# A change to a kernel

A Trainium2 kernel in raw Bass. Each change is traced through the code before it is run; then its result is given, and at the end why.

## The inputs

From the reference program:

~~~python
D_MODEL = 1024
BATCH = 1
SEQ = 2048
DEPTH = 1
DEC_BATCH = 8
DEC_SEQ = 8
PAST_LEN = 16384
PAGE_SIZE = 128
PLE_DIM = 256
MIX_WIDTH = D_MODEL
POOL_WIDTH = MIX_WIDTH // 2
POOL_WINDOWS = (2, 4, 8, 16)
POOL_GROUPS = len(POOL_WINDOWS)
POOL_GROUP_DIM = POOL_WIDTH // POOL_GROUPS
POOL_BUF = max(POOL_WINDOWS) - 1
GLA_VDIM = MIX_WIDTH - POOL_WIDTH
GLA_HEADS = 4
GLA_HEAD_V = GLA_VDIM // GLA_HEADS
GLA_KDIM = GLA_VDIM // 2
GLA_HEAD_K = GLA_KDIM // GLA_HEADS
GLA_GATE_RANK = 16
GLA_GATE_NORMALIZER = 16.0
GLA_CHUNK = 64
D_FF = 2816
CONV_W = 3
CONV_BUF = CONV_W - 1
EPS = 1e-6
SPLIT_IDX = (
    POOL_WIDTH,
    POOL_WIDTH + GLA_KDIM,
    POOL_WIDTH + 2 * GLA_KDIM,
    POOL_WIDTH + 2 * GLA_KDIM + GLA_VDIM,
    POOL_WIDTH + 2 * GLA_KDIM + GLA_VDIM + GLA_GATE_RANK,
)
IN_PROJ_DIM = SPLIT_IDX[-1] + GLA_VDIM
kernel_name = "pool_gla_hybrid_decode_step"
_drawn_inputs = setup_inputs
def setup_inputs(seed: int = 0) -> dict:
    key = jax.random.key(seed)
    ks = list(jax.random.split(key, 32))
    ctr = [0]
    def nrm(shape, scale):
        kk = ks[ctr[0]]
        ctr[0] += 1
        return jax.random.normal(kk, shape, jnp.float32) * scale
    def gain(shape):
        return 1.0 + nrm(shape, 0.02)
    Ld = (DEPTH,)
    return {
        "x_prompt": nrm((BATCH, SEQ, D_MODEL), 1.0),
        "x_sample": nrm((DEC_BATCH, DEC_SEQ, D_MODEL), 1.0),
        "state_pool": nrm(Ld + (DEC_BATCH, POOL_BUF, POOL_WIDTH), 1.0),
        "state_gla": nrm(Ld + (DEC_BATCH, GLA_HEADS, GLA_HEAD_K, GLA_HEAD_V), 1.0),
        "state_conv": nrm(Ld + (DEC_BATCH, CONV_BUF, D_FF), 1.0),
        "p_prompt": nrm(Ld + (BATCH, SEQ, PLE_DIM), 1.0),
        "p_sample": nrm(Ld + (DEC_BATCH, DEC_SEQ, PLE_DIM), 1.0),
        "g_pre_mix": gain(Ld + (D_MODEL,)),
        "w_in": nrm(Ld + (D_MODEL, IN_PROJ_DIM), D_MODEL ** -0.5),
        "w_gk2": nrm(Ld + (GLA_GATE_RANK, GLA_KDIM), GLA_GATE_RANK ** -0.5),
        "b_gk2": nrm(Ld + (GLA_KDIM,), 0.02),
        "w_pool": nrm(Ld + (POOL_GROUPS, POOL_GROUP_DIM, POOL_GROUP_DIM), POOL_GROUP_DIM ** -0.5),
        "pool_scale": gain(Ld + (POOL_WIDTH,)),
        "gla_norm": gain(Ld + (GLA_HEAD_V,)),
        "w_o": nrm(Ld + (MIX_WIDTH, D_MODEL), MIX_WIDTH ** -0.5),
        "g_post_mix": gain(Ld + (D_MODEL,)),
        "g_pre_ffn": gain(Ld + (D_MODEL,)),
        "w_up": nrm(Ld + (D_MODEL, 2 * D_FF), D_MODEL ** -0.5),
        "w_conv": nrm(Ld + (CONV_W, D_FF), CONV_W ** -0.5),
        "b_conv": nrm(Ld + (D_FF,), 0.02),
        "w_down": nrm(Ld + (D_FF, D_MODEL), D_FF ** -0.5),
        "g_post_ffn": gain(Ld + (D_MODEL,)),
        "w_ple": nrm(Ld + (PLE_DIM, D_MODEL), PLE_DIM ** -0.5),
        "w_ple_gate": nrm(Ld + (D_MODEL, D_MODEL), D_MODEL ** -0.5),
    }
def setup_inputs(seed=0):
    import zlib
    import numpy as np
    out = dict(_drawn_inputs(seed))
    spreads = {}
    factors = {'b_gk2': 6.265,
     'pool_scale': 4.401,
     'gla_norm': 6.177,
     'g_post_mix': 3.602,
     'g_pre_ffn': 2.809,
     'b_conv': 5.246,
     'g_post_ffn': 4.94}
    for name, (base, spread) in spreads.items():
        noise = np.random.default_rng([zlib.crc32(name.encode()), seed]).standard_normal(out[name].shape)
        drawn = base * np.exp(spread * noise) if base else spread * noise
        out[name] = __import__('jax').numpy.asarray(drawn.astype(out[name].dtype))
    for name, factor in factors.items():
        out[name] = (out[name] * factor).astype(out[name].dtype)
    return out
~~~

## The kernel

This version passes the check below. Parts that the changes do not touch are left out, as marked.

~~~python
from contextlib import ExitStack
import itertools
import concourse.bass as bass
from concourse import mybir
F32 = mybir.dt.float32
F32R = mybir.dt.float32r
U8 = mybir.dt.uint8
ALU = mybir.AluOpType
ACT = mybir.ActivationFunctionType
P = 128
D = 1024
KD = D // P
# ... lines 13 to 18 left out
FF = 2816
NF = FF // P
# ... lines 21 to 24 left out
LEVELS = (64, 32, 16, 8, 4, 2, 1)
TILES = ((0, 256, NS), (256, 384, 0), (640, 384, 0), (1024, 384, 0), (1408, 384, 0), (1792, 256, 0))
NT = len(TILES)
LAST = NT - 1
TM = 384
# ... lines 30 to 35 left out
DOWN_PARTS = ((0, 8), (8, 7), (15, 7))
SLOTS = 4
GBANKS = 3
# ... lines 39 to 41 left out
Y_PIECES = (((0, 3), (3, 6), (6, 8)), ((0, 4), (4, 7), (7, 8)))
# ... lines 43 to 49 left out
def plan():
    units, outs, ticks = [], [], []
    def ple(t, s):
# ... lines 53 to 94 left out
    t, kind, m = unit
    return t == LAST and (kind == "in" and m % 2 == 1 or kind == "gate" and m >= 3)
UNITS, OUTS, TICKS = plan()
# ... lines 98 to 109 left out
class Signal:
    def __init__(self, sem, counts, step=1):
        self.sem, self.step, self.seen = sem, step, 0
        self.first = [sum(counts[:t]) for t in range(len(counts) + 1)]
    def did(self, instruction, t, j=0):
        assert self.seen == self.first[t] + j, (self.seen, self.first, t, j)
        self.seen += 1
        instruction.then_inc(self.sem, self.step)
# ... lines 118 to 121 left out
    def at(self, t, j=0):
        assert t >= 0
        return self.sem, (self.first[t] + j + 1) * self.step
# ... lines 125 to 127 left out
    def did(self, instruction):
        self.n += 1
        instruction.then_inc(self.sem, 1)
    def now(self):
        return self.sem, self.n
def hybrid_layer(nc, x_feat, p_feat, z_feat, g_feat, state_gla, packed,
# ... lines 134 to 136 left out
    with ctx:
        base = [nc.sbuf_base + 31 & ~31]
        top = nc.sbuf_usable_end
        def region(words):
            o = base[0]
            base[0] += (4 * words + 31) // 32 * 32
            assert base[0] <= top, (base[0], top)
            return o
        def at(name, shape, offset, dtype=F32):
            return nc.alloc_sbuf_tensor_at(name, shape, dtype, offset=offset)
        def own(name, shape, dtype=F32):
            n = mybir.dt.size(dtype)
            for s in shape[1:]:
                n *= s
            return at(name, shape, region((n + 3) // 4), dtype)
# ... lines 152 to 167 left out
        of_seq = own("of_seq", [NS, NSEQ])
        of_head = own("of_head", [P, 2])
        first_rows = own("first_rows", [P, P])
        pair_rows = own("pair_rows", [P, P], F32R)
        second_row = own("second_row", [P, 1])
        eps = own("eps", [P, 1])
        const = own("const", [P, C_ALL])
        edge = own("edge", [P, POOLG, 16])
        z_past = own("z_past", [P, POOLG, 16])
        g_past = own("g_past", [P, 2, NF])
        g_state = own("g_state", [P, NSEQ, 2, NF])
        g_tail = own("g_tail", [P, NSEQ, 2, NF])
        S = own("S", [P, 4, 2, P])
        gains = const[:, C_GAINS:C_GAINS + 32].rearrange("p (m k) -> p m k", k=KD)
        taps = const[:, C_TAPS:C_TAPS + 3 * NF].rearrange("p (m k) -> p m k", k=NF)
        bias_conv = const[:, C_BCONV:C_BCONV + NF]
# ... lines 184 to 189 left out
        slot_at = [region(KD * P) for _ in range(SLOTS)]
        stage = [at(f"stage{s}", [P, KD, P], slot_at[s]) for s in range(SLOTS)]
        w_lo = [at(f"w_lo{s}", [P, KD, P], slot_at[s], F32R) for s in range(SLOTS)]
        hi_at = [region(KD * P) for _ in range(SLOTS)]
        w_hi = [at(f"w_hi{s}", [P, KD, P], hi_at[s], F32R) for s in range(SLOTS)]
        w_whole = [at(f"w_whole{s}", [P, KD, P], hi_at[s]) for s in range(SLOTS)]
# ... lines 196 to 208 stand in the diff
        xg_lo = mixer.put("xg_lo", [P, KD, TM], F32R)
        kT = mixer.put("kT", [P, 2, TM])
        qT = mixer.put("qT", [P, 2, TM])
# ... lines 212 to 224 left out
        after = Space(opnd_at, 2 * 2 * TM + 2 * 2 * CM * 64)
        win = [after.put(f"win{g}", [P, ZM]) for g in range(POOLG)]
        ple = at("ple", [P, 4, TM], v_at)
# ... lines 228 to 231 left out
        first = Space(xg_at, 2 * KD * TM)
        kd_m = first.put("kd_m", [NS, NSEQ, 2 * P])
        z_in = first.put("z_in", [P, NSEQ * HIST * POOLG])
        z_state = first.put("z_state", [P, NSEQ * HIST * POOLG])
        A_s = first.put("A_s", [NS, 2, 2, NS])
        down_at = region(KD * TM)
        ffn_out = at("ffn_out", [P, KD, TM], down_at)
# ... lines 239 to 242 left out
        yf = [conv.put(f"yf{n}", [P, TM]) for n in range(2)]
# ... lines 244 to 263 left out
        sq = at("sq", [P, 2, TM], sq_at)
# ... lines 265 to 270 left out
        total = own("total", [P, TM])
# ... lines 272 to 277 left out
        G = [ctx.enter_context(nc.psum_tensor(f"G{n}", [P, 512], F32)) for n in range(GBANKS)]
        X = [ctx.enter_context(nc.psum_tensor(f"X{n}", [P, 512], F32)) for n in range(8 - GBANKS)]
        def sem(name):
            return ctx.enter_context(nc.semaphore(name))
        def signal(name, counts=1, step=1):
            return Signal(sem(name), [counts] * NT if isinstance(counts, int) else counts, step)
        per_chunk = [chunks(t) for t in range(NT)]
        built, const_loaded, tables_loaded = sem("built"), sem("const_loaded"), sem("tables_loaded")
        landed = [sem(f"landed{s}") for s in range(SLOTS)]
        kept = [sem(f"kept{s}") for s in range(SLOTS)]
        hi_made, lo_made, ticks = sem("hi_made"), sem("lo_made"), sem("ticks")
        emptied = [sem(f"emptied{b}") for b in range(GBANKS)]
# ... lines 290 to 299 left out
        gk_abs_read, gk_logged, gk_min_made = signal("gk_abs_read"), signal("gk_logged"), signal("gk_min_made")
        cum_made = signal("cum_made", 2)
        qk_made, diag_made, diag_taken = signal("qk_made"), signal("diag_made"), signal("diag_taken")
        gap_made, decayed, operands = signal("gap_made", 7), signal("decayed", 7), signal("operands", 7)
        scored, taken = signal("scored", 7), signal("taken", 7)
        opnd_cleared = signal("opnd_cleared", 4)
        kd_gap_made, kd_decayed, cum_decayed = signal("kd_gap_made"), signal("kd_decayed"), signal("cum_decayed")
        kd_made, qb_made, kd_turned, kd_copied = signal("kd_made"), signal("qb_made"), signal("kd_turned"), signal("kd_copied")
        state_summed, state_made = signal("state_summed", per_chunk), signal("state_made", per_chunk)
        chunk_out, chunk_copied = signal("chunk_out", per_chunk), signal("chunk_copied", per_chunk)
# ... lines 310 to 312 left out
        out_squared, heads_summed, heads_rooted = signal("out_squared"), signal("heads_summed"), signal("heads_rooted")
        heads_spread = signal("heads_spread")
        rms_high_made, rms_rows_made = signal("rms_high_made", [0, 0] + [1] * (LAST - 1)), signal("rms_rows_made", [0, 0] + [1] * (LAST - 1))
        head_scaled, heads_gated = signal("head_scaled", HEADS), signal("heads_gated")
        pool_scaled, folds_made = sem("pool_scaled"), sem("folds_made")
        pool_hi_made, pool_lo_made = signal("pool_hi_made", POOLG), signal("pool_lo_made", POOLG)
        head_hi_made, head_lo_made = signal("head_hi_made", HEADS), signal("head_lo_made", HEADS)
        windows_made, z_saved = signal("windows_made", POOLG), signal("z_saved")
        u_made = signal("u_made", POOLG)
        o_squared, o_added, o_summed, o_rooted = signal("o_squared", KD), signal("o_added", KD - 1), signal("o_summed"), signal("o_rooted")
        mixed_made, x_mixed = signal("mixed_made", KD), signal("x_mixed", KD)
        f_hi_made, f_lo_made = signal("f_hi_made", KD), signal("f_lo_made", KD)
        f_squared, f_added, f_summed, f_rooted = signal("f_squared", KD), signal("f_added", [0] + [KD - 1] * LAST), signal("f_summed", [0] + [1] * LAST), signal("f_rooted")
        first_f_taken = sem("first_f_taken")
        past_put, past_saved = signal("past_put", NF), signal("past_saved", NF)
# ... lines 328 to 333 stand in the diff
        xg_hi_made, xg_lo_made = signal("xg_hi_made", KD), signal("xg_lo_made", KD)
        p_hi_made, p_lo_made = signal("p_hi_made"), signal("p_lo_made")
        gated, y_added = signal("gated", KD), signal("y_added", KD)
        def width(t):
            return TILES[t][1] + TILES[t][2]
# ... lines 339 to 359 left out
        def out_bank(name):
            n = OUT_NO[name]
            return n % GBANKS, n // GBANKS
        def evacuated(name):
            bank, before = out_bank(name)
            return emptied[bank], before + 1
# ... lines 366 to 378 left out
        def tick(name):
            return ticks, TICK_NO[name] + 1
# ... lines 381 to 389 left out
        def _(sp):
# ... lines 391 to 398 left out
            def keep_los(n):
                for k in range(keep_next[0], n + 1):
                    if FOLDED[k]:
                        sp.wait_ge(hi_made, HIS_MADE[k])
                        sp.dma_start(kept_hi[UNITS[k][2]], exact(w_hi[k % SLOTS][:, :, :])).then_inc(kept[k % SLOTS], 16)
                    if KEEP_LO[k]:
                        sp.wait_ge(lo_made, LOS_MADE[k])
                        sp.dma_start(kept_lo[KEPT_NO[UNITS[k][1:]]], exact(w_lo[k % SLOTS][:, :, :])).then_inc(
                            kept[k % SLOTS], 16)
                keep_next[0] = n + 1
            def load_unit(n):
                unit = UNITS[n]
                if n >= SLOTS:
                    keep_los(n - SLOTS + 1)
                    sp.wait_ge(*end_tick(UNITS[n - SLOTS]))
                    if KEEP_LO[n - SLOTS]:
                        sp.wait_ge(*keeping(n - SLOTS))
                if LOADS_BOTH[n]:
                    s = n % SLOTS
                    sp.dma_start(exact(w_hi[s][:, :, :]), kept_hi[unit[2]]).then_inc(landed[s], 16)
                    sp.dma_start(exact(w_lo[s][:, :, :]), kept_lo[KEPT_NO[unit[1:]]]).then_inc(landed[s], 16)
                    return
                if LOADS_LO[n]:
                    s = n % SLOTS
                    sp.dma_start(w_whole[s][:, :, :], source(unit)).then_inc(landed[s], 16)
                    sp.dma_start(exact(w_lo[s][:, :, :]), kept_lo[KEPT_NO[unit[1:]]]).then_inc(landed[s], 16)
# ... lines 425 to 428 left out
                sp.dma_start(dst, source(unit)).then_inc(landed[n % SLOTS], 16)
# ... lines 430 to 433 left out
            def store_y(t, a):
                first, last = Y_PIECES[t == LAST][a]
# ... lines 436 to 454 left out
            for n in range(SLOTS, len(UNITS)):
# ... lines 456 to 479 left out
                if (kind, m) == ("down", 10) and t == 0:
                    sp.wait_ge(*past_saved.at(0, NF - 1))
                    sp.dma_start(conv_sample[:, :, :, :], g_tail[:, :, :, :]).then_inc(others_stored, 16)
                if (kind, m) == ("down", 16) and t == LAST:
# ... lines 484 to 490 left out
                    sp.wait_ge(*past_saved.at(LAST, NF - 1))
# ... lines 492 to 499 left out
        def _(pool):
# ... lines 501 to 551 left out
            for t in range(NT):
                np_, zw = prompt(t), 16 + prompt(t) + (24 * NSEQ if small(t) else 0)
                if t:
                    pool.wait_ge(*tick((t - 1, "down", 3 * KD - 1)))
# ... lines 556 to 568 left out
                for g, w in enumerate(WINDOWS):
                    pool.wait_ge(*evacuated((t, "in", 8 + g)))
# ... lines 571 to 591 left out
                for f in range(NF):
# ... lines 593 to 596 left out
                    else:
                        pool.wait_ge(*f_lo_made.at(t, KD - 1))
                        if t:
                            pool.wait_ge(*past_saved.at(t - 1, NF - 1))
# ... lines 601 to 606 left out
                    pool.wait_ge(*evacuated((t, "up", 2 * f)))
# ... lines 608 to 612 left out
        def _(act):
# ... lines 614 to 619 left out
            def one_hi(n):
                if n < len(UNITS) and FOLDED[n]:
# ... lines 622 to 624 left out
                    act.wait_ge(folds_made, UNITS[n][2] + 1)
                    act.activation(w_hi[s][:, 0:POOLG, :].rearrange("p k c -> p (k c)"), X[fold_bank(n)][:, :],
                                   ACT.Copy).then_inc(hi_made, 1)
                elif n < len(UNITS) and not NATIVE[n] and not LOADS_BOTH[n]:
# ... lines 629 to 631 left out
                    act.activation(w_hi[s][:, 0:parts, :], whole[:, 0:parts, :], ACT.Copy).then_inc(hi_made, 1)
# ... lines 633 to 637 left out
            def square(src, ring, start, t, m, squared, added):
                if m >= 3:
                    act.wait_ge(*added.at(t, m - 3))
                out = ring[:, m % 2, :] if m else start
                squared.did(act.activation(out[:, 0:width(t)], src[:, 0:width(t)], ACT.Square), t, m)
# ... lines 643 to 681 left out
            def evacuate_in(t, m):
# ... lines 683 to 686 left out
                b, _n = out_bank((t, "in", m))
                w, np_ = width(t), prompt(t)
                act.wait_ge(*tick((t, "in", m)))
# ... lines 690 to 700 left out
                last.then_inc(emptied[b], 1)
# ... lines 702 to 712 left out
            def copy_v(t, c):
                b, _n = out_bank((t, "v", c))
                rows = P if c < chunks(t) else NS
                act.wait_ge(*tick((t, "v", c)))
                act.activation(v_tok[0:rows, c, :], G[b][0:rows, :], ACT.Copy).then_inc(emptied[b], 1)
# ... lines 718 to 725 left out
            def copy_out(t, c):
                first = 0 if c % 2 else 3
# ... lines 728 to 746 left out
            def pool_split(t, g):
                act.wait_ge(*u_made.at(t, g))
                act.wait_ge(*tick((t, "in", 15)))
                last = act.activation(h_hi[:, g, 0:prompt(t)], win[g][:, 16:16 + prompt(t)], ACT.Copy)
                if small(t):
                    last = act.activation(h_hi[:, g, prompt(t):width(t)].rearrange("p (s t) -> p s t", t=SLEN),
                                          of_samples(win[g], t)[:, :, 16:24], ACT.Copy)
# ... lines 754 to 757 left out
            def head_split(t, h):
                act.wait_ge(*head_scaled.at(t, h))
                head_hi_made.did(act.activation(h_hi[:, 4 + h, 0:width(t)], outT[:, h, 0:width(t)], ACT.Copy), t, h)
            def evacuate_o(t, m):
                b, _n = out_bank((t, "o", m))
                act.wait_ge(*tick((t, "o", m)))
                square(G[b], sq, total, t, m, o_squared, o_added)
                act.activation(mixed[:, m, 0:width(t)], G[b][:, 0:width(t)], ACT.Copy).then_inc(emptied[b], 1)
# ... lines 766 to 768 left out
            def f_split(t, m):
                w = width(t)
                act.wait_ge(*x_mixed.at(t, m))
                f_hi_made.did(act.activation(h_hi[:, m, 0:w], xr[t % 2][:, m, 0:w], ACT.Copy, scale=gains[:, 2, m:m + 1]), t, m)
            def f_square(t, m):
                square(xr[t % 2][:, m, :], sq, total, t, m, f_squared, f_added)
# ... lines 775 to 787 stand in the diff
                    last = act.activation(c[:, np_:w].rearrange("p (s t) -> p s t", t=SLEN), xs[:, :, 2:10],
                                          ACT.Identity, scale=tap, bias=bias)
                tap2_made.did(last, t, f)
                if f == 0:
                    act.preload_act_table(ACT.Gelu_apprx_tanh)
# ... lines 793 to 799 stand in the diff
                y_hi_made.did(act.activation(y_hi[:, f, 0:width(t)], yf[f % 2][:, 0:width(t)], ACT.Copy), t, f)
            def evacuate_down(t, m):
                b, _n = out_bank((t, "down", m))
                act.wait_ge(*tick((t, "down", 3 * m + 2)))
# ... lines 804 to 811 stand in the diff
            def x_split(t, m):
                act.wait_ge(*x_done.at(t, m))
# ... lines 814 to 820 stand in the diff
                act.wait_ge(*tick((t, "ple", m)))
                if t < LAST and 4 <= m < KD - 1:
                    act.wait_ge(*gated.at(t, m - 4))
                act.activation(ple_block(t, m)[:, 0:width(t)], G[b][:, 0:width(t)], ACT.Copy).then_inc(emptied[b], 1)
            def evacuate_gate(t, m):
                b, _n = out_bank((t, "gate", m))
                act.wait_ge(*tick((t, "gate", m)))
                if m >= 2:
                    act.wait_ge(*y_added.at(t, m - 2))
                act.activation(sig[:, m % 2, 0:width(t)], G[b][:, 0:width(t)], ACT.Sigmoid).then_inc(emptied[b], 1)
            def finish(n):
                t, kind, m = UNITS[n]
                if kind == "in":
                    evacuate_in(t, m)
                elif kind == "o":
# ... lines 836 to 841 stand in the diff
            for m in range(KD):
                square_x(0, m)
            act.wait_ge(built, 4)
            root_x(0)
# ... lines 846 to 852 left out
            for n, (t, kind, m) in enumerate(UNITS):
# ... lines 854 to 859 left out
                rounds_last = kind == "ple" or (kind, m) == ("gate", 0) and t < LAST or (kind, m, t) == ("o", 0, 0)
# ... lines 861 to 917 left out
                if (kind, m) == ("ple", 1) and t < LAST:
# ... lines 919 to 927 left out
                if kind == "up":
                    f = m // 2
                    if m == 0:
                        if t == 0:
                            root_o(t)
                            make_hi(n + 3)
                            for k in range(KD):
                                f_split(t, k)
                                first_square(xr[0][:, k, :], sq, total, k, f_squared, first_f_taken)
                        else:
                            act.preload_act_table_set(LN_EXP)
                        root_f(t)
                    if m % 2:
# ... lines 941 to 946 stand in the diff
                        act.preload_act_table_set(LN_EXP)
                    if t < LAST:
                        if 1 <= m <= KD:
# ... lines 950 to 961 left out
                    elif m == 2:
                        p_split(t)
                if t == LAST and kind == "ple":
# ... lines 965 to 977 left out
        def _(dve):
# ... lines 979 to 1011 left out
            def add_d(t, m):
                add_square(t, m, total, sq, d_squared, d_added)
# ... lines 1014 to 1068 left out
            def make_qk(t):
                w = width(t)
                for m in range(4):
                    dve.wait_ge(*evacuated((t, "in", m)))
# ... lines 1073 to 1159 left out
            def make_u(t, g):
# ... lines 1161 to 1163 left out
                first = 16
                if t == 0:
                    chain(dve.tensor_tensor(x[:, 16:32], x[:, 16:32], edge[:, g, :], ALU.mult))
                    dve.tensor_tensor(x[:, 16:32], x[:, 16:32], z[:, 16:32], ALU.subtract)
                    first = 32
# ... lines 1169 to 1174 left out
            def scale_pool_rows():
                dve.wait_ge(tables_loaded, 16)
                dve.tensor_tensor(w_pool, w_pool, scale_pool.unsqueeze(2).broadcast_to([P, POOLG, P]),
                                  ALU.mult).then_inc(pool_scaled, 1)
# ... lines 1179 to 1188 left out
            def gate_heads(t):
                w = width(t)
                dve.wait_ge(*out_squared.at(t))
                for h in range(HEADS):
                    dve.wait_ge(*evacuated((t, "in", 12 + h)))
# ... lines 1194 to 1233 left out
            def gate_scale(t, f):
                x, np_, w = gx[f % 2], prompt(t), width(t)
                b, _n = out_bank((t, "up", 2 * f))
                dve.wait_ge(*tick((t, "up", 2 * f)))
# ... lines 1238 to 1243 left out
                last = dve.tensor_tensor(x[:, 2:2 + np_], G[b][:, 0:np_], rms_up[:, 0:np_], ALU.mult)
                if small(t):
                    xs = x[:, 2 + np_:2 + np_ + 10 * NSEQ].rearrange("p (s t) -> p s t", t=10)
                    last = dve.tensor_tensor(xs[:, :, 2:10], G[b][:, np_:w].rearrange("p (s t) -> p s t", t=SLEN),
                                             rms_up[:, np_:w].rearrange("p (s t) -> p s t", t=SLEN), ALU.mult)
                last.then_inc(emptied[b], 1)
            def add_taps(t, f):
                x, c, np_, w = gx[f % 2], cg[f % 2], prompt(t), width(t)
                for k in (1, 0):
                    dve.wait_ge(*(tap2_made if k else tap1_made).at(t, f))
                    tap = taps[:, k, f:f + 1]
                    last = dve.scalar_tensor_tensor(c[:, 0:np_], x[:, k:k + np_], tap, c[:, 0:np_], ALU.mult, ALU.add)
                    if small(t):
                        xs = x[:, 2 + np_:2 + np_ + 10 * NSEQ].rearrange("p (s t) -> p s t", t=10)[:, :, k:k + SLEN]
                        cs = c[:, np_:w].rearrange("p (s t) -> p s t", t=SLEN)
                        last = dve.scalar_tensor_tensor(cs, xs, tap, cs, ALU.mult, ALU.add)
                    (tap1_made if k else tap0_made).did(last, t, f)
            def gate_up(t, f):
                c, w = cg[f % 2], width(t)
                b, _n = out_bank((t, "up", 2 * f + 1))
                dve.wait_ge(*gelu_made.at(t, f))
# ... lines 1265 to 1275 stand in the diff
                w = width(t)
                x = ffn_out[:, m, 0:w]
                dve.wait_ge(*d_rooted.at(t))
                ffn_made.did(dve.scalar_tensor_tensor(x, x, gains[:, 3, m:m + 1], rms[:, 0:w], ALU.mult, ALU.mult), t, m)
            def add_ffn(t, m):
                x = xr[t % 2][:, m, 0:width(t)]
                dve.wait_ge(*ffn_made.at(t, m))
                x_done.did(dve.tensor_tensor(x, x, ffn_out[:, m, 0:width(t)], ALU.add), t, m)
            def add_two_ffn(t, m):
                x, two = xr[t % 2][:, m:m + 2, 0:width(t)], slice(m, m + 2)
                dve.wait_ge(*ffn_made.at(t, m + 1))
                x_done.did_two(dve.tensor_tensor(x, x, ffn_out[:, two, 0:width(t)], ALU.add), t, m)
# ... lines 1288 to 1303 left out
            def gate(t, m):
                w = width(t)
                x = sig[:, m % 2, 0:w]
                dve.wait_ge(*evacuated((t, "gate", m)))
# ... lines 1308 to 1322 left out
            for n, (t, kind, m) in enumerate(UNITS):
# ... lines 1324 to 1397 left out
                if kind == "up":
# ... lines 1399 to 1419 left out
                    elif m:
                        gate_up(t, f - 1)
                if kind == "down":
                    if m == 0:
# ... lines 1424 to 1430 stand in the diff
                            add_x(t + 1, m - 1)
                        if m == 9:
                            low_of_x(t + 1)
                        if m in (11, 12):
# ... lines 1435 to 1442 left out
                        if m in (16, 17, 18):
                            h_rest(t + 1, 2 * m - 30)
                            h_rest(t + 1, 2 * m - 29)
                    elif m == 2:
# ... lines 1447 to 1452 stand in the diff
                        for k in range(2):
                            norm_ffn(t, k)
                            add_ffn(t, k)
                        for k in range(2, KD, 2):
# ... lines 1457 to 1465 left out
        def _(pe):
            readers = [()] * (8 - GBANKS)
            def take(bank, *read):
                for r in readers[bank]:
                    pe.wait_ge(*r)
# ... lines 1471 to 1476 stand in the diff
                w = width(t)
                pe.matmul(ps[:, 0:w], l_hi, r_hi[:, 0:w], start=start, stop=False)
                pe.matmul(ps[:, 0:w], l_lo, r_hi[:, 0:w], start=False, stop=False)
                return pe.matmul(ps[:, 0:w], l_hi, r_lo[:, 0:w], start=False, stop=stop)
            def open_bank(name):
                bank, before = out_bank(name)
                if before:
                    pe.wait_ge(emptied[bank], before)
                return G[bank]
# ... lines 1486 to 1511 left out
            def scores(t, n):
                nc_, np_ = chunks(t), prompt(t)
                first, keys = 2 * (n % 2), P - LEVELS[n] if LEVELS[n] >= 16 else P
# ... lines 1515 to 1555 left out
            def sum_state(t, c):
                take(c, state_made.at(t, c))
                pe.wait_ge(*kd_copied.at(t))
                pe.wait_ge(*evacuated((t, "v", c)))
# ... lines 1560 to 1564 left out
            def out_chunk(t, c):
                first = 0 if c % 2 else 3
                for b in range(2):
                    take(first + b, chunk_copied.at(t, c))
                pe.wait_ge(*evacuated((t, "v", c)))
# ... lines 1570 to 1587 left out
            def out_small(d):
                np_ = prompt(0)
                if d == 0:
                    for b in range(2):
                        take(3 + b, (small_copied, 1))
                    pe.wait_ge(*evacuated((0, "v", chunks(0))))
# ... lines 1594 to 1661 left out
            def sum_f(t):
                take(3, f_rooted.at(t))
                pe.wait_ge(*f_added.at(t, KD - 2))
                f_summed.did(ones_sum(X[3], total, t), t)
            def sum_d(t):
                take(4, d_rooted.at(t))
                pe.wait_ge(*d_added.at(t, KD - 2))
                d_summed.did(ones_sum(X[4], total, t), t)
            def halves_ready(n):
                if NATIVE[n]:
                    pe.wait_ge(*landing(n))
                elif LOADS_BOTH[n]:
                    pe.wait_ge(*landing(n))
                elif LOADS_LO[n]:
                    pe.wait_ge(hi_made, HIS_MADE[n])
                else:
                    pe.wait_ge(lo_made, LOS_MADE[n])
            def whole_unit(n, hi, lo, ready=None):
                t, kind, m = UNITS[n]
                s = n % SLOTS
                halves_ready(n)
                ps = open_bank((t, kind, m))
                for k in range(KD):
                    if kind == "o" and FOLDED[n + 2] and k == (KD - 1 if m == 2 else 2):
                        fold(n + 2)
                    if ready:
                        pe.wait_ge(*ready(t, k))
# ... lines 1689 to 1694 stand in the diff
                for _ in range(count):
                    pe.matmul(ps[:, 0:P], ones[:, :], ones[:, :], start=True, stop=True)
            def units_by_block(first, count, hi, lo, ready, lag=0, meanwhile=None, warm=0):
                t = UNITS[first][0]
                banks = [G[out_bank(UNITS[n])[0]] for n in range(first, first + count)]
                open_bank(UNITS[first])
                keep_warm(banks[0], warm)
                for step in range(KD + lag):
# ... lines 1703 to 1706 left out
                    for n, ps in enumerate(banks):
                        s = (first + n) % SLOTS
                        k = step - lag if n == count - 1 else step
                        if k == 0:
                            open_bank(UNITS[first + n])
                            halves_ready(first + n)
                        if 0 <= k < KD:
                            last = product(ps, t, w_hi[s][:, k, :], w_lo[s][:, k, :], hi[:, k, :], lo[:, k, :],
                                           k == 0, k == KD - 1)
                            if k == KD - 1:
                                last.then_inc(ticks, 1)
            def values(n, banks):
                t, kind, m = UNITS[n]
                s = n % SLOTS
                hi, lo = (w[s].rearrange("p (k c) d -> p k (c d)", k=2) for w in (w_hi, w_lo))
                halves_ready(n)
                for c in range(pieces(t)):
# ... lines 1724 to 1726 left out
                    ps = banks[c][0:some.stop - some.start, :]
# ... lines 1728 to 1731 left out
                    if m == 7:
                        last.then_inc(ticks, 1)
                if m < 7:
                    last.then_inc(ticks, 1)
            def native_by_block(first, count, operand, ready):
                t = UNITS[first][0]
                for k in range(KD):
                    pe.wait_ge(*ready.at(t, k))
                    for n in range(first, first + count):
                        if k == 0:
                            open_bank(UNITS[n])
                            halves_ready(n)
                        ps = G[out_bank(UNITS[n])[0]][:, 0:width(t)]
                        last = pe.matmul(ps, stage[n % SLOTS][:, k, :], operand[:, k, 0:width(t)],
                                         start=k == 0, stop=k == KD - 1)
                        if k == KD - 1:
                            last.then_inc(ticks, 1)
            def ple_out(n, q):
                t, kind, half = UNITS[n]
                s = n % SLOTS
                if q == 0:
                    halves_ready(n)
                    pe.wait_ge(*p_lo_made.at(t))
                ps = open_bank((t, "ple", 4 * half + q))
                for k in range(2):
                    last = product(ps, t, w_hi[s][:, 4 * k + q, :], w_lo[s][:, 4 * k + q, :], p_hi[:, k, :], p_lo[:, k, :],
                                   k == 0, k == 1)
                last.then_inc(ticks, 1)
            def down_part(n):
                t, kind, m = UNITS[n]
                s = n % SLOTS
                first, parts = DOWN_PARTS[m % 3]
                halves_ready(n)
                name = (t, "down", m // 3)
                ps = G[out_bank(name)[0]] if m % 3 else open_bank(name)
# ... lines 1767 to 1774 stand in the diff
            pe.wait_ge(built, 3)
            sum_x(0)
            units_by_block(0, 2, h_hi, h_lo, h_lo_made.at, 2, warm=20)
# ... lines 1778 to 1781 left out
            for n, (t, kind, m) in enumerate(UNITS):
                if kind == "in" and FOLDED[n + 2]:
                    fold(n + 2)
                if kind == "in":
                    if 4 <= m < 8:
                        values(n, v_banks)
                    elif t or m >= 2:
                        whole_unit(n, h_hi, h_lo, None if m else h_lo_made.at)
# ... lines 1790 to 1808 left out
                elif kind == "ple":
# ... lines 1810 to 1817 left out
                elif kind == "gate":
# ... lines 1819 to 1825 left out
                elif kind == "o":
                    if t == 0 and m == 0:
                        units_by_block(n, 2, h_hi, h_lo, mix_lo_made, 0, lambda k: fold(n + 3) if k == 5 else None)
                    elif t or m > 1:
                        whole_unit(n, h_hi, h_lo, None if m else mix_lo_made)
                    if t == 0 and m in (0, 2):
                        sum_small_states(m // 2)
                elif kind == "up":
                    if m == 0 and t == 0:
                        sum_small_states(2)
# ... lines 1836 to 1841 stand in the diff
                        sum_f(t)
                else:
                    down_part(n)
                    if t < LAST:
# ... lines 1846 to 1853 left out
_OUTS = [(D * (SEQ + NS),), (P, POOLG, 16), (1, 1, HEADS, KDIM, VDIM), (P, 2, NF),
         (P, NSEQ * HIST * POOLG), (1, NSEQ, HEADS, KDIM, VDIM), (P, NSEQ, 2, NF)]
def kernel(**inputs):
# ... lines 1857 to 1859 left out
    def units(w, cols, width=P):
# ... lines 1861 to 1870 left out
    def by_tokens(tiles):
        rows, begin = [], 0
        for p0, np_, ns in TILES:
            end = begin + D * (np_ + ns)
# ... lines 1875 to 1894 left out
    for first, name in ((C_GAINS, "g_pre_mix"), (C_GAINS + 8, "g_post_mix"), (C_GAINS + 16, "g_pre_ffn"),
                        (C_GAINS + 24, "g_post_ffn"), (C_TAPS, "w_conv"), (C_BCONV, "b_conv"), (C_SCALE, "pool_scale"),
                        (C_BGK, "b_gk2"), (C_GHEAD, "gla_norm")):
# ... lines 1898 to 1925 left out
~~~

## The check

Each version is built for the chip and then run in the instruction-level simulator with its race detector on. The run must end, and the outputs must be finite and agree with the reference within bounds. A version can fail by a data race, a semaphore race, a deadlock, NaN or inf, wrong values, a read of memory that it has not written, or a refusal by the build. The simulator fills memory that was never written with NaN and refuses most reads of bytes that still belong to an earlier tile.

## Change 1, to the kernel above

~~~diff
--- before.py
+++ after.py
@@ -196,13 +196,16 @@
         xr_at = [region(KD * TM) for _ in range(2)]
         xr = [at(f"xr{n}", [P, KD, TM], xr_at[n]) for n in range(2)]
         S_s = at("S_s", [P, NSEQ, 2, P], xr_at[1])
-        h_hi = own("h_hi", [P, KD, TM], F32R)
-        h_at = region(KD * TM)
+        h_hi_at = region(2 * KD * TM)
+        h_at = h_hi_at + 4 * KD * TM
+        h_hi = at("h_hi", [P, KD, TM], h_hi_at, F32R)
+        h_both = at("h_both", [P, 2, KD, TM], h_hi_at, F32R)
         h_lo = at("h_lo", [P, KD, TM], h_at, F32R)
         h_full = at("h_full", [P, KD, TM], h_at)
         y_at = region(2 * NF * TM)
         y_hi = at("y_hi", [P, NF, TM], y_at, F32R)
         y_lo = at("y_lo", [P, NF, TM], y_at + 4 * NF * TM, F32R)
+        y_both = at("y_both", [P, 2, NF, TM], y_at, F32R)
         mixer = Space(y_at, 2 * NF * TM)
         xg_at = mixer.next
         xg_hi = mixer.put("xg_hi", [P, KD, TM], F32R)
@@ -328,6 +331,8 @@
         tap2_made, tap1_made, tap0_made = signal("tap2_made", NF), signal("tap1_made", NF), signal("tap0_made", NF)
         gelu_made, gelu_scaled = signal("gelu_made", NF), signal("gelu_scaled", NF)
         y_hi_made, y_lo_made = signal("y_hi_made", NF), signal("y_lo_made", NF)
+        up_copied, up_gated = signal("up_copied", [0] * LAST + [NF]), signal("up_gated", [0] * LAST + [NF])
+        d_copied = signal("d_copied", [0] * LAST + [KD])
         d_squared, d_added, d_summed, d_rooted = signal("d_squared", KD), signal("d_added", KD - 1), signal("d_summed"), signal("d_rooted")
         ffn_made = signal("ffn_made", KD)
         x_done = signal("x_done", KD)
@@ -775,13 +780,15 @@
             def root_f(t):
                 act.wait_ge(*f_summed.at(t) if t else (first_f_taken, KD))
                 f_rooted.did(root(rms_up, X[3 if t else 4], t), t)
+            def y_ready(t, f):
+                return up_gated.at(t, f) if t == LAST else evacuated((t, "up", 2 * f + 1))
             def conv_gelu(t, f):
                 x, c, np_, w = gx[f % 2], cg[f % 2], prompt(t), width(t)
                 tap, bias = taps[:, 2, f:f + 1], bias_conv[:, f:f + 1]
                 act.wait_ge(*evacuated((t, "up", 2 * f)))
                 act.wait_ge(*past_put.at(t, f))
                 if f >= 2:
-                    act.wait_ge(*evacuated((t, "up", 2 * f - 3)))
+                    act.wait_ge(*y_ready(t, f - 2))
                 last = act.activation(c[:, 0:np_], x[:, 2:2 + np_], ACT.Identity, scale=tap, bias=bias)
                 if small(t):
                     xs = x[:, 2 + np_:2 + np_ + 10 * NSEQ].rearrange("p (s t) -> p s t", t=10)
@@ -793,7 +800,7 @@
                 act.wait_ge(*tap0_made.at(t, f))
                 gelu_made.did(act.activation(c[:, 0:w], c[:, 0:w], ACT.Gelu_apprx_tanh), t, f)
             def y_split(t, f):
-                act.wait_ge(*evacuated((t, "up", 2 * f + 1)))
+                act.wait_ge(*y_ready(t, f))
                 if t == 0 and f == 0:
                     act.wait_ge(others_stored, 16)
                     act.wait_ge(small_summed, NSEQ)
@@ -804,8 +811,20 @@
                 if m == 0:
                     act.wait_ge(*past_saved.at(t, NF - 1))
                     act.wait_ge(*y_lo_made.at(t, NF - 1))
+                if t == LAST:
+                    d_copied.did(act.activation(ffn_out[:, m, 0:width(t)], G[b][:, 0:width(t)], ACT.Copy), t, m)
+                    return
                 square(G[b], sq, total, t, m, d_squared, d_added)
                 act.activation(ffn_out[:, m, 0:width(t)], G[b][:, 0:width(t)], ACT.Copy).then_inc(emptied[b], 1)
+            def square_joined(m):
+                act.wait_ge(*evacuated((LAST, "down", m)))
+                square(ffn_out[:, m, :], sq, total, LAST, m, d_squared, d_added)
+            def copy_up(f):
+                b, _n = out_bank((LAST, "up", 2 * f + 1))
+                act.wait_ge(*tick((LAST, "up", 2 * f + 1)))
+                if f >= 2:
+                    act.wait_ge(*y_lo_made.at(LAST, f - 2))
+                up_copied.did(act.activation(yf[f % 2][:, 0:width(LAST)], G[b][:, 0:width(LAST)], ACT.Copy), LAST, f)
             def root_d(t):
                 act.wait_ge(*d_summed.at(t))
                 d_rooted.did(root(rms, X[4], t), t)
@@ -814,7 +833,7 @@
                 xg_hi_made.did(act.activation(xg_hi[:, m, 0:width(t)], xr[t % 2][:, m, 0:width(t)], ACT.Copy), t, m)
             def p_split(t):
                 act.wait_ge(*p_loaded.at(t))
-                act.wait_ge(*evacuated((t, "up", 2 * NF - 1)))
+                act.wait_ge(*y_ready(t, NF - 1))
                 p_hi_made.did(act.activation(p_hi[:, :, 0:width(t)], p_in[:, :, 0:width(t)], ACT.Copy), t)
             def evacuate_ple(t, m):
                 b, _n = out_bank((t, "ple", m))
@@ -836,6 +855,8 @@
                     evacuate_o(t, m)
                 elif kind == "gate":
                     evacuate_gate(t, m)
+                elif kind == "up" and t == LAST and m % 2:
+                    copy_up(m // 2)
                 elif kind == "down" and m % 3 == 2:
                     evacuate_down(t, m // 3)
             act.preload_act_table_set(LN_EXP)
@@ -941,6 +962,10 @@
                         conv_gelu(t, f)
                     elif m:
                         y_split(t, f - 1)
+                if t == LAST and kind == "down" and m % 3 == 1 and m > 1:
+                    square_joined(m // 3 - 1)
+                if (t, kind, m) == (LAST, "ple", 0):
+                    square_joined(KD - 1)
                 if kind == "down":
                     if m == 0:
                         y_split(t, NF - 1)
@@ -1265,11 +1290,26 @@
                 gelu_scaled.did(dve.tensor_tensor(c[:, 0:w], c[:, 0:w], rms_up[:, 0:w], ALU.mult), t, f)
                 dve.wait_ge(*gelu_scaled.at(t, f))
                 dve.wait_ge(*tick((t, "up", 2 * f + 1)))
+                if t == LAST:
+                    y = yf[f % 2][:, 0:w]
+                    dve.wait_ge(*up_copied.at(t, f))
+                    join(y, b, w)
+                    dve.wait_ge(*evacuated((t, "up", 2 * f + 1)))
+                    up_gated.did(dve.tensor_tensor(y, c[:, 0:w], y, ALU.mult), t, f)
+                    return
                 dve.tensor_tensor(yf[f % 2][:, 0:w], c[:, 0:w], G[b][:, 0:w], ALU.mult).then_inc(emptied[b], 1)
+            def join(out, b, w):
+                dve.tensor_tensor(out, out, G[b][:, w:2 * w], ALU.add).then_inc(emptied[b], 1)
+            def y_ready(t, f):
+                return up_gated.at(t, f) if t == LAST else evacuated((t, "up", 2 * f + 1))
+            def join_down(t, m):
+                b, _n = out_bank((t, "down", m))
+                dve.wait_ge(*d_copied.at(t, m))
+                join(ffn_out[:, m, 0:width(t)], b, width(t))
             def y_rest(t, f):
                 w = width(t)
                 dve.wait_ge(*y_hi_made.at(t, f))
-                dve.wait_ge(*evacuated((t, "up", 2 * f + 1)))
+                dve.wait_ge(*y_ready(t, f))
                 y_lo_made.did(dve.tensor_tensor(y_lo[:, f, 0:w], yf[f % 2][:, 0:w], exact(y_hi[:, f, 0:w]),
                                                 ALU.subtract), t, f)
             def norm_ffn(t, m):
@@ -1424,7 +1464,12 @@
                         gate_up(t, NF - 1)
                     if m == 1:
                         y_rest(t, NF - 1)
-                    if m % 3 == 0 and m >= 6:
+                    if t == LAST:
+                        if m % 3 == 0 and m:
+                            join_down(t, m // 3 - 1)
+                        if m % 3 == 1 and m >= 6:
+                            add_d(t, m // 3 - 1)
+                    elif m % 3 == 0 and m >= 6:
                         add_d(t, m // 3 - 1)
                     if t < LAST:
                         if 2 <= m <= KD:
@@ -1447,6 +1492,7 @@
                         p_rest(t)
                 if t == LAST and kind == "ple":
                     if m == 0:
+                        join_down(t, KD - 1)
                         add_d(t, KD - 1)
                     else:
                         make_lo(n + 2)
@@ -1471,6 +1517,15 @@
                 readers[bank] = read
             def turn(out, in_, n=P):
                 return pe.transpose(out, in_, ident[0:n, 0:n])
+            def wide_product(ps, t, l_hi, l_lo, r_both, first, last):
+                w = width(t)
+                both = ps[:, 0:2 * w].rearrange("p (a c) -> p a c", a=2)
+                if first:
+                    pe.matmul(both, l_hi, r_both, start=True, stop=False)
+                end = pe.matmul(ps[:, 0:w], l_lo, r_both[:, 0, :], start=False, stop=last and first)
+                if not first:
+                    end = pe.matmul(both, l_hi, r_both, start=False, stop=last)
+                return end
             def ones_sum(ps, src, t, start=True, stop=True):
                 return pe.matmul(ps[:, 0:width(t)], ones[:, :], src[:, 0:width(t)], start=start, stop=stop)
             def product(ps, t, l_hi, l_lo, r_hi, r_lo, start, stop):
@@ -1689,6 +1744,15 @@
                     last = product(ps, t, w_hi[s][:, k, :], w_lo[s][:, k, :], hi[:, k, :], lo[:, k, :], k == 0, k == KD - 1)
                     if k == KD - 1:
                         last.then_inc(ticks, 1)
+            def wide_unit(n):
+                t, kind, m = UNITS[n]
+                s = n % SLOTS
+                halves_ready(n)
+                ps = open_bank((t, kind, m))
+                for k in range(KD):
+                    last = wide_product(ps, t, w_hi[s][:, k, :], w_lo[s][:, k, :], h_both[:, :, k, 0:width(t)],
+                                        k == 0, k == KD - 1)
+                last.then_inc(ticks, 1)
             def mix_lo_made(t, k):
                 return pool_lo_made.at(t, k) if k < POOLG else head_lo_made.at(t, k - POOLG)
             def keep_warm(ps, count):
@@ -1767,8 +1831,12 @@
                 for k in range(parts):
                     if m < 3:
                         pe.wait_ge(*y_lo_made.at(t, first + k))
-                    last = product(ps, t, w_hi[s][:, k, :], w_lo[s][:, k, :], y_hi[:, first + k, :], y_lo[:, first + k, :],
-                                   first + k == 0, first + k == NF - 1)
+                    if t == LAST:
+                        last = wide_product(ps, t, w_hi[s][:, k, :], w_lo[s][:, k, :], y_both[:, :, first + k, 0:width(t)],
+                                            first + k == 0, first + k == NF - 1)
+                    else:
+                        last = product(ps, t, w_hi[s][:, k, :], w_lo[s][:, k, :], y_hi[:, first + k, :],
+                                       y_lo[:, first + k, :], first + k == 0, first + k == NF - 1)
                 last.then_inc(ticks, 1)
             pe.wait_ge(built, 1)
             keep_warm(G[0], 28)
@@ -1836,6 +1904,8 @@
                         sum_o(t)
                         sum_small_states(3)
                         units_by_block(n, 3, h_hi, h_lo, f_lo_made.at, 5, first_f_block, warm=10)
+                    elif t == LAST and m % 2:
+                        wide_unit(n)
                     elif t or m > 2:
                         whole_unit(n, h_hi, h_lo, None if m else f_lo_made.at)
                     if m == 0 and t:
~~~

### Trace

1. Hunks in order.
- Layout: `h_hi` and `h_lo` become halves of `region(2 * KD * TM)`, with new views `h_both` and `y_both`.
- Signals: `up_copied`, `up_gated` and `d_copied`, counted only at LAST.
- ACT: `y_ready` replaces `evacuated((t, "up", 2f+1))` in `conv_gelu`, `y_split` and `p_split`.
- ACT: `evacuate_down` only copies at LAST; `square_joined` and `copy_up` are new, with their places in `finish` and the unit loop.
- DVE: `gate_up` gets a LAST branch, and `join`, `y_ready`, `join_down` are new. `y_rest` and the `add_d` schedule change.
- PE: `wide_product` and `wide_unit` are new, used in `down_part` and in odd `up` units at LAST.

2. Layout. `h_at = h_hi_at + 4 * KD * TM` = base + 12288 bytes, a multiple of 32. `h_both[:, 1, k]` starts 8·384 words after `h_both[:, 0, k]`, which is exactly `h_lo[:, k]`. `y_both` steps 22·384 words, equal to the `4 * NF * TM` offset of `y_lo`. Total space is the same 2·KD·TM words. All views are F32R, and the bytes are written through `h_hi`/`h_lo` and `y_hi`/`y_lo`. Dim 0 remains the only partition step.

3. Widths. `TILES[5]` is (1792, 256, 0), so w = 256 and 2w = 512 fp32 = 2048 bytes, one whole bank of `G` ([P, 512]). `both` is [P, 2, 256] and `r_both` is `h_both[:, :, k, 0:256]`, also [P, 2, 256]. The moving size is 512, the limit the Trainium skill's TensorE page gives. Legal.

4. Do the flags keep the sums right? At k = 0, `pe.matmul(both, l_hi, r_both, start=True)` clears the bank and writes all 512 columns. Then `l_lo` times hi adds to columns 0:256. For k = 1..6 there are two accumulating matmuls. At k = 7, `l_lo` comes first and `both` closes with `stop=last` over all columns. The PSUM page's rule (add where the bit is set) gives left = hi·hi + lo·hi, right = hi·lo. For `down`, only `first + k == 0` starts, in part m % 3 = 0, and 21 stops. Left plus right is the old three-term product up to rounding.

5. Operand readiness. `wide_unit` has no `f_lo_made` wait. Unit `up` 0 at LAST goes through `whole_unit(..., f_lo_made.at)`, which waits k = 0..7 on the same PE queue, so unit 1 follows those waits. `down_part` retains `y_lo_made` for m < 3, and `y_lo` is made after `y_hi_made`. Closed.

6. `up` evacuation, f = 0. ACT `copy_up(0)`: waits the tick, copies G[b][:, 0:256] to `yf[0]`, raises `up_copied`. DVE: waits `up_copied.at(t, f)`, then `join` adds G[b][:, 256:512] and increments `emptied[b]`. Only one input is in PSUM. ACT's read has completed before the DVE read of the same bank, so no collision. DVE then waits `evacuated(...)`, which covers its own read-after-write, multiplies by `c` and raises `up_gated`. One `emptied` increment per output, as before.

7. `yf` reuse at f = 2: `copy_up(2)` writes `yf[0]` after `y_lo_made.at(LAST, 0)`. That subtraction waited for `y_hi_made` and `y_ready`, so all earlier readers and the gating write are done. For f = 0 and 1 the slots were last used as `yf` in tile 4; ACT's `evacuate_down(4, 0)` already waited `y_lo_made.at(4, NF - 1)` and then wrote in that region; tile 5's `mixed` lies there too, and ACT's `f_split(LAST, k)` has waited `x_mixed` for every k before `copy_up(0)`. At f = 21 the wait is for y_lo 19. Closed.

8. `cg` reuse: `conv_gelu(f)` waits `y_ready(t, f - 2)` = `up_gated`. The old `emptied` would now fire before `c` is read, and the replacement is present. `p_split` likewise waits `up_gated` of 21.

9. Can the `up` chain lock? `finish` handles unit 2f+1 with `copy_up(f)`. It needs the tick of 2f+1 and `y_lo_made(f - 2)`. The last `y_rest` stands at `down` 1 and the last `gate_up` at `down` 0, so the pattern is `gate_up(f-1)` at 2f and `y_rest(f-1)` at 2f+1; the lines for middle trips are left out. Then y_rest(f-2) is at 2f-1, and its inputs are y_split(f-2) at ACT unit 2f-2 and gate_up(f-2) at 2f-2. With f = 10: copy_up(10) for unit 21 needs y_rest(8) in DVE unit 19, which needs nothing of ACT beyond unit 19. The bank for unit 21 was that of unit 18, released by `gate_scale(9)`. Unit 22 needs unit 19's bank, released by the join in `gate_up(9)` at DVE unit 20; that needs gelu 9, in ACT unit 19, and copy 9, in `finish` for unit 19. `y_split(9)` is at ACT unit 20, after copy 9. No cycle whichever of `finish` and `conv_gelu` comes first.

10. `down` at LAST. ACT copies output 0 in `finish` for unit 2, DVE `join_down(0)` at unit 3, ACT `square_joined(0)` at unit 4 (`m > 1`). Squares follow at 7, 10, ..., 22 for 1..6 and at `ple` 0 for 7. Joins: units 3..21 give 0..6, `ple` 0 gives 7. `add_d`: units 7..22 give 1..6, `ple` 0 gives 7: seven adds, as `KD - 1` counts. Square 3 at unit 13 waits `d_added.at(t, 0)`, made by add_d(1) at unit 7. The `did` order holds.

11. Banks there: output 3 (unit 9) takes output 0's bank, joined at DVE unit 3. Output 2 (unit 6) takes that of `up` 43, joined in `gate_up(21)` at `down` 0. `down` 2 waits y_lo 21, made at DVE unit `down` 1, and ACT's y_split(21) at `down` 0 follows `copy_up(21)`. No cycle. `join_down(0)` waits `d_copied`, whose ACT copy waited `y_lo_made` 21 from DVE unit 1, earlier than unit 3.

12. The overlap of `ffn_out` with the conv buffers: the first write still sits behind `past_saved` and `y_lo_made` of NF - 1. `norm_ffn` rewrites `ffn_out` after `d_rooted`, which follows the sum, all adds and all squares, each square behind its `evacuated`. Closed, also for DVE's own joins.

13. The tail: could ACT wait for a `ple` tick before square 7 while PE sits in `sum_d`? `finish` in its printed branches has no `ple`, and the LAST-and-`ple` block stands after the new `square_joined(KD - 1)`. DVE runs `join_down(7)` directly before `add_d(7)`. The `ple` output that reuses `down` 7's bank needs only that join, which depends on ACT's copy for `down` 23. PE's `ple` lines are left out, but nothing printed forms a cycle.

14. Semaphores: `emptied[b]` is raised by ACT or DVE, each increment separated from the next by PE's `open_bank` wait and a tick. The three new signals have one producer each. Names are defined before they are called.

15. Weighing: the riskiest access is the DVE join of the bank's right half next to ACT's copy of the left half. `dve.wait_ge(*up_copied.at(t, f))` and `d_copied` close it. The moved `emptied` is matched by `y_ready`. What remains is risk in left-out lines that might use the old `emptied` as proof of gating, or fix another `y_rest` place. The forecast is a pass.

Verdict before the run: it passes the check (chance of passing: 84 in 100).

### Result

The version read memory that it had not written, or went out of bounds.

~~~text
RuntimeError: Attempt to read data for sbuf tensor h_both_87 (id: 44) accessed memory that's potentially conflicting with
  - h_hi_86 (line 146, 
~~~

## Trying a fix

The message refuses a read made through `h_both` (id 44) because bytes it covers were written under `h_hi`, allocated at line 146; the text is cut after that, so any further conflicting name is unseen. The change allocates `h_hi`, `h_lo` and `h_both` as separate tensors. `f_split` writes `h_hi`, while `wide_unit` reads the same bytes through `h_both`. The offsets agree: 8·384 words per half, as step 2 counts. The ownership does not. The line `h_both = at("h_both", ...)` set it off. `y_both`, read by `down_part` at LAST, repeats the slip over `y_hi` and `y_lo`. A repair has to make writer and reader use one tensor. Slicing the halves out of each `both` tensor does so at the definitions and leaves every wait and wide matmul alone.

~~~diff
--- before.py
+++ after.py
@@ -199,12 +199,10 @@
         h_hi_at = region(2 * KD * TM)
         h_at = h_hi_at + 4 * KD * TM
-        h_hi = at("h_hi", [P, KD, TM], h_hi_at, F32R)
         h_both = at("h_both", [P, 2, KD, TM], h_hi_at, F32R)
-        h_lo = at("h_lo", [P, KD, TM], h_at, F32R)
+        h_hi, h_lo = h_both[:, 0, :, :], h_both[:, 1, :, :]
         h_full = at("h_full", [P, KD, TM], h_at)
         y_at = region(2 * NF * TM)
-        y_hi = at("y_hi", [P, NF, TM], y_at, F32R)
-        y_lo = at("y_lo", [P, NF, TM], y_at + 4 * NF * TM, F32R)
         y_both = at("y_both", [P, 2, NF, TM], y_at, F32R)
+        y_hi, y_lo = y_both[:, 0, :, :], y_both[:, 1, :, :]
         mixer = Space(y_at, 2 * NF * TM)
         xg_at = mixer.next
~~~

Both halves are now written and read under one tensor, so the refused read has a single owner. Addresses, strides and the space total stay as they were. The printed uses only slice `h_hi`, `h_lo`, `y_hi` and `y_lo`, which an access pattern also allows. The risks are a left-out line that needs a tensor handle, an ownership check coarser than bytes where `h_full` or the mixer tensors overlap, and a later fault that the refusal hid. A pass is more likely than not. Chance of passing: 80 in 100.

The patched version passed the check.

The run confirms that writing and reading each pair of halves under one tensor satisfies the check, although `h_full` and the mixer tensors still lie over the same bytes; no run tested the `y_both` hunk alone, and the patched version was not run on a chip. Addresses, waits and matmuls are the same as before, so the patch only quiets the check, and it gives up nothing of the change.

## Why change 1 failed

The check counts bytes as belonging to the tensor that wrote them, so equal addresses do not help. That rule comes from the message and from the stated check on bytes of an earlier tile. Before the change, `product` read these operands by their writers' names. By the code only the checker objects: the PE queue has already waited for `f_lo_made` in `up` unit 0, and a chip would read the same bytes (not run).

The trace in hindsight. Step 2 went wrong. It wrote "the bytes are written through `h_hi`/`h_lo` and `y_hi`/`y_lo`" and stopped at equal addresses and dtype, assuming that a read under a third name is allowed. `at(...)` calls `nc.alloc_sbuf_tensor_at` each time, so each name is a tensor of its own. No printed line writes `h_both` or `y_both`, and the check as stated refuses most reads of bytes that belong to another tile; that sufficed before the run.

Step 5 showed that the values are ready in time, which does not answer whose bytes they are. Step 15 then ranked the join of the two PSUM halves as riskiest and did not return to the new names. The arithmetic of steps 3, 4 and 10 recounts correctly, and the patched version leaves the matmuls, joins and signals as they were.

To carry over. carried over: when a change reads through a tensor allocated over the bytes of others, check that the bytes it reads were last written under that tensor or through slices of it; for most reads matching addresses and correct waits do not satisfy this checker.
